# A change to a kernel

A Trainium2 kernel in Tile. Each change is traced through the code before it is run; then its result is given, and at the end why.

## The reference

~~~python
import jax, jax.numpy as jnp
from jax import lax
import numpy as np
D_MODEL = 1024
BATCH = 1
SEQ = 512
DEPTH = 1
GRID_W = 64
CTX_LEN = 256
N_HEADS = 4
D_KEY = D_MODEL // 2
D_VAL = D_MODEL
HEAD_K = D_KEY // N_HEADS
HEAD_V = D_VAL // N_HEADS
DECAY_RANK = 16
DECAY_TAU = 16.0
CHUNK = 64
D_CONV = D_MODEL
CONV_W = 3
D_FF = ((-(-8 * D_MODEL // 3)) + 255) // 256 * 256
EPS = 1e-6
IN_SPLITS = (D_KEY, D_KEY, D_VAL, D_VAL, 2 * DECAY_RANK, D_CONV, D_CONV, D_CONV, D_MODEL, D_MODEL)
N_IN = sum(IN_SPLITS)
kernel_name = "hybrid_gla_shortconv_dit_block"
def rmsnorm(x, g):
    xf = x.astype(jnp.float32)
    y = xf * lax.rsqrt(jnp.mean(xf * xf, axis=-1, keepdims=True) + EPS)
    return (y * g.astype(jnp.float32)).astype(x.dtype)
def modulate(h, shift, scale):
    return h * (1.0 + scale[:, None, :]) + shift[:, None, :]
def gla_chunked(q, k, v, log_a, s0):
    Bn, H, T, K = q.shape
    V = v.shape[-1]
    N = T // CHUNK
    f = lambda t: t.astype(jnp.float32).reshape(Bn, H, N, CHUNK, t.shape[-1])
    q, k, v, log_a = f(q), f(k), f(v), f(log_a)
    q = q * (K ** -0.5)
    b = jnp.cumsum(log_a, axis=3)
    b_mid = b[:, :, :, CHUNK // 2 - 1:CHUNK // 2, :]
    b_last = b[:, :, :, CHUNK - 1:, :]
    causal = jnp.tril(jnp.ones((CHUNK, CHUNK), dtype=bool))
    scores = jnp.einsum('bhnik,bhnjk->bhnij', q * jnp.exp(b - b_mid), k * jnp.exp(b_mid - b))
    scores = jnp.where(causal, scores, 0.0)
    o_intra = jnp.einsum('bhnij,bhnjv->bhniv', scores, v)
    kv = jnp.einsum('bhnjk,bhnjv->nbhkv', k * jnp.exp(b_last - b), v)
    decay = jnp.moveaxis(jnp.exp(b_last[:, :, :, 0, :]), 2, 0)
    def step(s, inp):
        d, kv_n = inp
        return d[..., None] * s + kv_n, s
    s_final, s_before = lax.scan(step, s0.astype(jnp.float32), (decay, kv))
    o_inter = jnp.einsum('bhnik,nbhkv->bhniv', q * jnp.exp(b), s_before)
    return (o_intra + o_inter).reshape(Bn, H, T, V), s_final
def gla_bidir(q, k, v, la_f, la_b, s0_f, s0_b):
    o_f, s_f = gla_chunked(q, k, v, la_f, s0_f)
    flip = lambda t: jnp.flip(t, axis=2)
    o_b, s_b = gla_chunked(flip(q), flip(k), flip(v), flip(la_b), s0_b)
    return o_f + flip(o_b), s_f, s_b
def project(h, w_in, w_dec_up, b_dec):
    Bn, T, _ = h.shape
    z = h @ w_in
    q, k, v, g, dd, cb, cc, ch, ga, gb = jnp.split(z, np.cumsum(IN_SPLITS)[:-1].tolist(), axis=-1)
    dd = dd.reshape(Bn, T, 2, DECAY_RANK)
    zd = jnp.einsum('btdr,drk->dbtk', dd, w_dec_up) + b_dec[:, None, None, :]
    log_a = jax.nn.log_sigmoid(zd.astype(jnp.float32)) / DECAY_TAU
    heads = lambda t, hd: t.reshape(Bn, T, N_HEADS, hd).transpose(0, 2, 1, 3)
    return (heads(q, HEAD_K), heads(k, HEAD_K), heads(v, HEAD_V), g,
            heads(log_a[0], HEAD_K), heads(log_a[1], HEAD_K), cb, cc, ch, ga, gb)
def seq_conv(u, w):
    pad = CONV_W // 2
    T = u.shape[1]
    up = jnp.pad(u, ((0, 0), (pad, pad), (0, 0)))
    y = up[:, 0:T] * w[0]
    for j in range(1, CONV_W):
        y = y + up[:, j:j + T] * w[j]
    return y
def merge_branches(o, g, cb, cc, ch, ga, gb, rows, g_head, w_gla_out, w_conv, w_conv_out, w_mix_out):
    Bn, H, T, V = o.shape
    o = rmsnorm(o, g_head).transpose(0, 2, 1, 3).reshape(Bn, T, H * V).astype(g.dtype)
    y_gla = (o * jax.nn.silu(g)) @ w_gla_out
    u = cc * ch
    if rows is None:
        uc = seq_conv(u, w_conv)
    else:
        uc = seq_conv(u.reshape(Bn * rows, T // rows, -1), w_conv).reshape(Bn, T, -1)
    y_conv = (cb * uc) @ w_conv_out
    merged = jax.nn.sigmoid(ga) * y_gla + jax.nn.sigmoid(gb) * y_conv
    return merged @ w_mix_out
def swiglu(h, w_in, w_out):
    a, b = jnp.split(h @ w_in, 2, axis=-1)
    return (jax.nn.silu(a) * b) @ w_out
def setup_inputs(seed: int = 0) -> dict:
    key = jax.random.key(seed)
    ks = jax.random.split(key, 20)
    nrm = lambda k, shape, s: jax.random.normal(k, shape, jnp.float32) * s
    return {
        "x": nrm(ks[0], (BATCH, SEQ, D_MODEL), 1.0),
        "c": nrm(ks[1], (BATCH, D_MODEL), 1.0),
        "ctx": nrm(ks[2], (BATCH, CTX_LEN, D_MODEL), 1.0),
        "c_ctx": nrm(ks[3], (D_MODEL,), 1.0),
        "w_ada": nrm(ks[4], (DEPTH, D_MODEL, 6 * D_MODEL), 0.5 * D_MODEL ** -0.5),
        "b_ada": nrm(ks[5], (DEPTH, 6 * D_MODEL), 0.01),
        "g_mix": 1.0 + nrm(ks[6], (DEPTH, D_MODEL), 0.02),
        "w_in": nrm(ks[7], (DEPTH, D_MODEL, N_IN), D_MODEL ** -0.5),
        "w_dec_up": nrm(ks[8], (DEPTH, 2, DECAY_RANK, D_KEY), DECAY_RANK ** -0.5),
        "b_dec": nrm(ks[9], (DEPTH, 2, D_KEY), 0.1),
        "g_head": 1.0 + nrm(ks[10], (DEPTH, HEAD_V), 0.02),
        "w_gla_out": nrm(ks[11], (DEPTH, D_VAL, D_MODEL), D_VAL ** -0.5),
        "w_conv": nrm(ks[12], (DEPTH, CONV_W, D_CONV), CONV_W ** -0.5),
        "w_conv_out": nrm(ks[13], (DEPTH, D_CONV, D_MODEL), D_CONV ** -0.5),
        "w_mix_out": nrm(ks[14], (DEPTH, D_MODEL, D_MODEL), D_MODEL ** -0.5),
        "g_ffn": 1.0 + nrm(ks[15], (DEPTH, D_MODEL), 0.02),
        "w_ffn_in": nrm(ks[16], (DEPTH, D_MODEL, 2 * D_FF), D_MODEL ** -0.5),
        "w_ffn_out": nrm(ks[17], (DEPTH, D_FF, D_MODEL), D_FF ** -0.5),
        "g_final": 1.0 + nrm(ks[18], (D_MODEL,), 0.02),
    }
def reference(x, c, ctx, c_ctx, w_ada, b_ada, g_mix, w_in, w_dec_up, b_dec, g_head, w_gla_out,
              w_conv, w_conv_out, w_mix_out, g_ffn, w_ffn_in, w_ffn_out, g_final):
    rows = x.shape[1] // GRID_W
    bc = ctx.shape[0]
    zeros_state = jnp.zeros((bc, N_HEADS, HEAD_K, HEAD_V), jnp.float32)
    for l in range(DEPTH):
        last = l == DEPTH - 1
        mod_lat = jnp.split(jax.nn.silu(c) @ w_ada[l] + b_ada[l], 6, axis=-1)
        mod_ctx = jnp.split(jax.nn.silu(c_ctx)[None, :] @ w_ada[l] + b_ada[l], 6, axis=-1)
        sh1, sc1, gt1, sh2, sc2, gt2 = mod_lat
        sh1c, sc1c, gt1c, sh2c, sc2c, gt2c = mod_ctx
        pl = project(modulate(rmsnorm(x, g_mix[l]), sh1, sc1), w_in[l], w_dec_up[l], b_dec[l])
        pc = project(modulate(rmsnorm(ctx, g_mix[l]), sh1c, sc1c), w_in[l], w_dec_up[l], b_dec[l])
        o_c, s_cf, s_cb = gla_bidir(pc[0], pc[1], pc[2], pc[4], pc[5], zeros_state, zeros_state)
        o_l, _, _ = gla_bidir(pl[0], pl[1], pl[2], pl[4], pl[5], s_cf, s_cb)
        mix_l = merge_branches(o_l, pl[3], pl[6], pl[7], pl[8], pl[9], pl[10], rows, g_head[l],
                               w_gla_out[l], w_conv[l], w_conv_out[l], w_mix_out[l])
        x = x + gt1[:, None, :] * mix_l
        if not last:
            mix_c = merge_branches(o_c, pc[3], pc[6], pc[7], pc[8], pc[9], pc[10], None, g_head[l],
                                   w_gla_out[l], w_conv[l], w_conv_out[l], w_mix_out[l])
            ctx = ctx + gt1c[:, None, :] * mix_c
        x = x + gt2[:, None, :] * swiglu(modulate(rmsnorm(x, g_ffn[l]), sh2, sc2), w_ffn_in[l], w_ffn_out[l])
        if not last:
            ctx = ctx + gt2c[:, None, :] * swiglu(modulate(rmsnorm(ctx, g_ffn[l]), sh2c, sc2c),
                                                  w_ffn_in[l], w_ffn_out[l])
    return rmsnorm(x, g_final)
_drawn_inputs = setup_inputs
def setup_inputs(seed=0):
    import zlib
    import numpy as np
    out = dict(_drawn_inputs(seed))
    spreads = {}
    factors = {'ctx': 14.554,
     'c_ctx': 22.611,
     'b_ada': 4.45,
     'g_mix': 6.622,
     'w_dec_up': 3.214,
     'b_dec': 64.0,
     'g_head': 176.717,
     'g_ffn': 64.0,
     'g_final': 23.818}
    for name, (base, spread) in spreads.items():
        noise = np.random.default_rng([zlib.crc32(name.encode()), seed]).standard_normal(out[name].shape)
        drawn = base * np.exp(spread * noise) if base else spread * noise
        out[name] = __import__('jax').numpy.asarray(drawn.astype(out[name].dtype))
    for name, factor in factors.items():
        out[name] = (out[name] * factor).astype(out[name].dtype)
    return out
~~~

## The kernel

This version passes the check below.

~~~python
from contextlib import ExitStack
import concourse.bass as bass
import concourse.tile as tile
from concourse import mybir
from concourse._compat import with_exitstack
from concourse.masks import make_identity
F32 = mybir.dt.float32
F32R = mybir.dt.float32r
BF16 = mybir.dt.bfloat16
U8 = mybir.dt.uint8
AF = mybir.ActivationFunctionType
ALU = mybir.AluOpType
PSUM = bass.MemoryType.PSUM
P = 128
D = 1024
KT = D // P
T = 512
TC = 256
NT = T // P
NC_ = TC // P
H = 4
HV = 256
CH = 64
DFF = 2816
FT = DFF // P
EPS = 1e-6
INV_TAU = 1.0 / 16.0
QSCALE = 128.0 ** -0.5
ORDER0 = "B 46 F0 4 kt0 2 F1 4 kv0 2 kt1 4 kv1 4 A 8 o 4 ot"
ORDER = "B 46 F0 4 kt0 2 F1 4 kv0 2 kt1 4 kv1 4 A 8 o 4 ot"
ORDER3 = "B 24 F0 4 kt0 2 F1 4 kv0 2 kt1 4 kv1 4 o 4 ot"
CQ, CK, CV, CG, CD = 0, 512, 1024, 2048, 3072
CCB, CCC, CCH, CGA, CGB = 3104, 4128, 5152, 6176, 7200
R_GM, R_GF, R_BA, R_GH, R_BD, R_WC, R_N = 0, 8, 16, 64, 66, 74, 98
@with_exitstack
def hybrid_block(ctx: ExitStack, tc: tile.TileContext, x, c, ctxt, c_ctx, w_ada, b_ada, g_mix, w_in,
                 w_dec_up, b_dec, g_head, w_gla_out, w_conv, w_conv_out, w_mix_out, g_ffn,
                 w_ffn_in, w_ffn_out, g_final, out):
    nc = tc.nc
    x, ctxt, out = x[0], ctxt[0], out[0]
    w_ada, w_in, w_gla_out, w_conv_out, w_mix_out = (w[0] for w in (w_ada, w_in, w_gla_out, w_conv_out, w_mix_out))
    w_ffn_in, w_ffn_out = w_ffn_in[0], w_ffn_out[0]
    cst = ctx.enter_context(tc.tile_pool(name="cst", bufs=1))
    wp = ctx.enter_context(tc.tile_pool(name="wp", bufs=3))
    up = ctx.enter_context(tc.tile_pool(name="up", bufs=1))
    sm = ctx.enter_context(tc.tile_pool(name="sm", bufs=4))
    ps = ctx.enter_context(tc.tile_pool(name="ps", bufs=8, space=PSUM))
    NU = 10
    NX = 29
    G3 = 4
    def u2(name, dt=F32, shape=(P, 512)):
        return up.tile(list(shape), dt, tag="u2", name=name, bufs=NU)
    def uv(name, dt=F32, shape=(P, 512)):
        return up.tile(list(shape), dt, tag="uv", name=name, bufs=6)
    def hbig(name):
        t = [up.tile([P, 4, T], F32R, tag="hb", name=f"{name}{i}", bufs=4) for i in range(4)]
        return t[:2], t[2:]
    def uh(name, dt=F32, shape=(P, 512)):
        return up.tile(list(shape), dt, tag="uh", name=name, bufs=8)
    def uo(name, dt=F32, shape=(P, 512)):
        return up.tile(list(shape), dt, tag="uo", name=name, bufs=8)
    def ux(name, dt=F32, shape=(P, 512)):
        return ep.tile(list(shape), dt, tag="ux", name=name, bufs=NX)
    def bank(name, shape=(P, 512)):
        return ps.tile(list(shape), F32, tag="ps", name=name, bufs=3)
    def gbank(name, shape=(P, 512)):
        return ps.tile(list(shape), F32, tag="pg", name=name, bufs=5)
    def f32(ap):
        return ap.bitcast(F32)
    def split(src, hi, lo):
        nc.scalar.copy(hi, src)
        nc.vector.tensor_sub(lo, src, f32(hi))
    def raw_unit(src, name):
        a, b = src.shape[0] // P, src.shape[1]
        r = wp.tile([P, a, b], F32, tag="raw", name=f"r_{name}", bufs=4)
        nc.sync.dma_start(r, src.rearrange("(a p) b -> p a b", p=P))
        return r
    def split_raw(r, name):
        shp = list(r.shape)
        hi = wp.tile(shp, F32R, tag="whi", name=f"h_{name}", bufs=4)
        lo = wp.tile(shp, F32R, tag="wlo", name=f"l_{name}", bufs=4)
        split(r, hi, lo)
        return hi, lo
    class Slab:
        def __init__(self, w, c0, n, name, k0=0, k1=KT):
            per = 1024 // n
            self.u = []
            for k in range(k0, k1, per):
                e = min(k + per, k1)
                hl = split_raw(raw_unit(w[k * P:e * P, c0:c0 + n], f"{name}_{k}"), f"{name}_{k}")
                self.u += [(hl, i) for i in range(e - k)]
            self.k0 = k0
        def at(self, k, cs):
            (hi, lo), i = self.u[k - self.k0]
            return hi[:, i, cs], lo[:, i, cs]
    pinned = [False]
    def pin(ins):
        if pinned[0]:
            tc.keep_in_program_order(ins)
    def mm(*a, **k):
        pin(nc.tensor.matmul(*a, **k))
    def tr(*a):
        pin(nc.tensor.transpose(*a))
    def mm3(o, a, b, start, stop):
        mm(o, a[0], b[0], start=start, stop=False)
        mm(o, a[0], b[1], start=False, stop=False)
        mm(o, a[1], b[0], start=False, stop=stop)
    def rstd_of(ss, n, width, name):
        r = sm.tile([P, n], F32, tag=f"rs{n}", name=f"rs_{name}")
        nc.scalar.activation(r, ss, AF.Sqrt, bias=eps, scale=1.0 / width)
        nc.vector.reciprocal(r, r)
        return r
    c_rows = cst.tile([16, P], F32, name="c_rows")
    nc.sync.dma_start(c_rows[0:8, :], c.rearrange("o (r f) -> (o r) f", f=P))
    nc.sync.dma_start(c_rows[8:16, :], c_ctx.rearrange("(r f) -> r f", f=P))
    w_ada_v = w_ada[:, :2 * D].rearrange("(q a p) (s f) -> q p a s f", q=2, p=P, s=2)
    def ada_load(f):
        us = []
        for q in range(2):
            u = wp.tile([P, 4, 2, P], F32, tag="raw", name=f"r_wa{f}_{q}", bufs=4)
            for s_ in range(2):
                nc.sync.dma_start(u[:, :, s_, :], w_ada_v[q][:, :, s_, f * P:(f + 1) * P])
            us.append(u)
        return us
    wa = {0: ada_load(0)}
    ident = cst.tile([P, P], F32, name="ident")
    make_identity(nc, ident)
    eps = cst.tile([P, 1], F32, name="eps")
    nc.vector.memset(eps, EPS)
    ones = cst.tile([P, P], F32, name="ones")
    nc.vector.memset(ones, 1.0)
    smask = cst.tile([P, TC + T], BF16, name="smask")
    nc.vector.memset(smask, 1.0)
    nc.vector.memset(smask.rearrange("p (n c) -> p n c", c=CH)[:, :, 0:1], 0.0)
    zeros = cst.tile([P, T], BF16, name="zeros")
    nc.vector.memset(zeros, 0.0)
    masks = []
    for d in range(2):
        m = u2(f"m{d}")
        s = 1 if d == 0 else -1
        nc.gpsimd.memset(m, 1.0)
        nc.gpsimd.affine_select(out=m[:, :P], in_=m[:, :P], compare_op=ALU.is_ge, fill=0.0, base=0,
                                pattern=[[s, P]], channel_multiplier=-s)
        mk = cst.tile([P, NT, P], U8, name=f"mask{d}")
        for s_ in range(NT):
            nc.vector.tensor_copy(mk[:, s_, :], m[:, :P])
        masks.append(mk)
    TP = []
    for d in range(2):
        t = cst.tile([P, NT, P], F32, name=f"TP{d}")
        nc.vector.memset(t, 0.0)
        TP.append(t)
    cps = bank("cps")
    nc.tensor.transpose(cps[:, :16], c_rows, ident[:16, :16])
    c2 = cst.tile([P, 16], F32, name="c2")
    silu_c = nc.scalar.activation(c2, cps[:, :16], AF.Silu)
    c2v = c2.rearrange("p (s k) -> p k s", s=2)
    vrow = u2("vrow")
    vec = cst.tile([P, R_N], F32, name="vec")
    def small_vectors():
        for r0, src in ((R_GM, g_mix), (R_GF, g_ffn), (R_BA, b_ada), (R_GH, g_head)):
            n = src.shape[1] // P
            nc.sync.dma_start(vrow[r0:r0 + n, :P], src.rearrange("o (r f) -> (o r) f", f=P))
        nc.sync.dma_start(vrow[R_BD:R_BD + 8, :P], b_dec[0].rearrange("d (r f) -> (d r) f", f=P))
        nc.sync.dma_start(vrow[R_WC:R_WC + 24, :P], w_conv[0].rearrange("d (r f) -> (d r) f", f=P))
        vps = bank("vps")
        nc.tensor.transpose(vps[:, :R_N], vrow[:R_N, :P], ident[:R_N, :R_N])
        nc.vector.tensor_copy(vec, vps[:, :R_N])
    hp = tc.alloc_tile_pool(name="hp", bufs=1)
    xsT = hp.tile([P, KT, T], F32, name="xsT")
    xcT = hp.tile([P, KT, TC], F32, name="xcT")
    def tokens(i):
        src, dst, j = (x, xsT, i) if i < NT else (ctxt, xcT, i - NT)
        xt = hp.tile([P, D], F32, tag="xt", name=f"xt{i}", bufs=6)
        nc.sync.dma_start(xt, src[j * P:(j + 1) * P, :])
        junk = hp.tile([P, D], F32, tag="jk", name=f"junk{i}", bufs=1)
        ss = sm.tile([P, 1], F32, tag="ss", name=f"ss{i}")
        nc.scalar.activation(junk, xt, AF.Square, accum_out=ss)
        r = rstd_of(ss, 1, D, f"x{i}")
        nc.vector.tensor_scalar_mul(xt, xt, r)
        for hh_ in range(2):
            tp = gbank(f"xtp{i}_{hh_}", (P, 4, P))
            for k in range(4):
                nc.tensor.transpose(tp[:, k, :], xt[:, (hh_ * 4 + k) * P:(hh_ * 4 + k + 1) * P], ident)
            if hh_ == 0:
                nc.scalar.copy(dst[:, :4, j * P:(j + 1) * P], tp)
            else:
                nc.vector.tensor_copy(dst[:, 4:, j * P:(j + 1) * P], tp)
    modT = cst.tile([P, KT, 2, 2], F32, name="modT")
    gs = cst.tile([P, KT, 2], F32, name="gs")
    rows = {}
    def ada_rows(f):
        rows[f] = gbank(f"ada{f}")
        for q in range(2):
            for k in range(4):
                nc.tensor.matmul(rows[f][0:2, :256], c2v[:, q * 4 + k, :], wa[f][q][:, k].rearrange("p s f -> p (s f)"),
                                 start=(q + k == 0), stop=(q == 1 and k == 3))
    hhi, hlo = hbig("h")
    h = [(hhi[k // 4][:, k % 4, :], hlo[k // 4][:, k % 4, :]) for k in range(KT)]
    hc = []
    def mod_split(src, f, j, hi, lo):
        g_, sh = gs[:, f, j:j + 1], modT[:, f, 0, j:j + 1]
        nc.scalar.activation(hi, src[:, f, :], AF.Identity, scale=g_, bias=sh)
        nc.vector.tensor_scalar(src[:, f, :], src[:, f, :], g_, sh, ALU.mult, ALU.add)
        nc.vector.tensor_sub(lo, src[:, f, :], f32(hi))
    def modulate(f):
        rsb = sm.tile([2, 256], F32, tag="adar", name=f"adar{f}", bufs=2)
        nc.vector.tensor_copy(rsb, rows[f][0:2, :256])
        cp = gbank(f"adac{f}")
        for s_ in range(2):
            nc.tensor.transpose(cp[:, 2 * s_:2 * s_ + 2], rsb[:, s_ * P:(s_ + 1) * P], ident[0:2, 0:2])
        nc.vector.tensor_tensor(modT[:, f], cp[:, 0:4].rearrange("p (s c) -> p s c", s=2),
                                vec[:, R_BA + f:R_BA + f + KT + 1:KT].unsqueeze(2).broadcast_to([P, 2, 2]), ALU.add)
        nc.vector.scalar_tensor_tensor(gs[:, f, :], modT[:, f, 1, :], 1.0,
                                       vec[:, R_GM + f:R_GM + f + 1].broadcast_to([P, 2]), ALU.add, ALU.mult)
        mod_split(xsT, f, 0, *h[f])
    def wdu_load():
        wraw = u2("wraw")
        whi_ = u2("wdhi", F32R)
        for d in range(2):
            for r in range(4):
                nc.sync.dma_start(wraw[d * 64 + r * 16:d * 64 + r * 16 + 16, :], w_dec_up[0, d])
        nc.vector.tensor_copy(whi_, wraw)
        for d in range(2):
            a = d * 64
            nc.vector.tensor_copy(wdu[a:a + 32, :], f32(whi_)[a:a + 32, :])
            nc.vector.tensor_sub(wdu[a + 32:a + 64, :], wraw[a + 32:a + 64, :], f32(whi_)[a + 32:a + 64, :])
    wdu = cst.tile([P, 512], F32R, name="wdu")
    ddT = cst.tile([P, TC + T], F32R, name="ddT")
    ada_rows(0)
    with tc.issue_after(silu_c.ins):
        tokens(0)
    tokens(1)
    wa[1] = ada_load(1)
    ada_rows(1)
    tokens(2)
    tokens(3)
    small_vectors()
    for f in range(2, KT):
        wa[f] = ada_load(f)
        ada_rows(f)
        modulate(f - 2)
        if f == 5:
            wdu_load()
    def proj(slab, j, name, rhs=None, lo=0, n=T, o=None):
        o = bank(name) if o is None else o
        for _ in proj_steps(slab, j, o, rhs, lo, n):
            pass
        return o
    def proj_steps(slab, j, o, rhs=None, lo=0, n=T):
        rhs = rhs or h
        for k in range(KT):
            if k:
                yield
            mm3(o[:, lo:lo + n], slab.at(k, slice(j * P, (j + 1) * P)),
                (rhs[k][0][:, lo:lo + n], rhs[k][1][:, lo:lo + n]), k == 0, k == KT - 1)
    def run(steps):
        for _ in steps:
            pass
    pr = [dict(v=[None] * (NC_ + NT)) for _ in range(H)]
    stv = [u2(f"st{i}", F32, (P, 4, P)) for i in range(2)]
    def v_slab(hd):
        n = HV + 32 if hd == 0 else HV
        units = []
        per = 1024 // n
        for k in range(0, KT, per):
            e = min(k + per, KT)
            r = wp.tile([P, e - k, n], F32, tag="raw", name=f"r_v{hd}_{k}", bufs=4)
            nc.sync.dma_start(r[:, :, :HV], w_in[k * P:e * P, CV + hd * HV:CV + (hd + 1) * HV].rearrange("(a p) b -> p a b", p=P))
            if hd == 0:
                nc.sync.dma_start(r[:, :, HV:], w_in[k * P:e * P, CD:CD + 32].rearrange("(a p) b -> p a b", p=P))
            hi, lo = split_raw(r, f"v{hd}_{k}")
            units += [(hi[:, i, :], lo[:, i, :]) for i in range(e - k)]
        pr[hd]["vw"] = units
    def kq_slab(hd):
        r = []
        for q in range(2):
            t = wp.tile([P, 4, 256], F32, tag="raw", name=f"r_kq{hd}_{q}", bufs=4)
            nc.sync.dma_start(t[:, :, 0:P], w_in[q * 512:(q + 1) * 512, CK + hd * P:CK + (hd + 1) * P].rearrange("(a p) b -> p a b", p=P))
            nc.sync.dma_start(t[:, :, P:], w_in[q * 512:(q + 1) * 512, CQ + hd * P:CQ + (hd + 1) * P].rearrange("(a p) b -> p a b", p=P))
            r.append(split_raw(t, f"kq{hd}_{q}"))
        kq = Slab.__new__(Slab)
        kq.u, kq.k0 = [(r[k // 4], k % 4) for k in range(KT)], 0
        pr[hd]["kq"] = kq
    def v_tile(hd, i):
        units = pr[hd]["vw"]
        n = HV + 32 if hd == 0 else HV
        if i % 2 == 0:
            pr[hd]["vt", i // 2] = uv(f"v{hd}_{i // 2}", F32, (P, 2, HV))
        o = bank(f"v{hd}_{i}")
        for k in range(KT):
            yield
            a = hc[k] if i < NC_ else h[k]
            j = (i if i < NC_ else i - NC_) * P
            mm3(o[:, :n], (a[0][:, j:j + P], a[1][:, j:j + P]), units[k], k == 0, k == KT - 1)
        t = pr[hd]["vt", i // 2][:, i % 2, :]
        if hd > 0 and i < 3:
            nc.vector.tensor_copy(t, o[:, :HV])
        else:
            nc.scalar.copy(t, o[:, :HV])
        pr[hd]["v"][i] = t
        if hd == 0:
            st = stv[i // 4][:, i % 4, :].rearrange("p (d m l r) -> p d m l r", d=2, m=2, l=2)
            ddr = o[:, HV:HV + 32].rearrange("p (d r) -> p d r", d=2)
            ddh = sm.tile([P, 2, 16], F32R, tag="ddh", name=f"ddh{i}", bufs=2)
            nc.vector.tensor_copy(ddh, ddr)
            for m in range(2):
                nc.vector.tensor_copy(st[:, :, m, 0, :], f32(ddh))
                nc.vector.tensor_sub(st[:, :, m, 1, :], ddr, f32(ddh))
    def k_tile(hd, ctx_):
        if "kT" not in pr[hd]:
            pr[hd]["kT"] = gp.tile([P, TC + T], F32, tag="kT", name=f"kT{hd}", bufs=2)
        kT = pr[hd]["kT"]
        if ctx_:
            o = bank(f"kc{hd}")
            yield
            yield from proj_steps(pr[hd]["kq"], 0, o, hc, 0, TC)
            nc.scalar.copy(kT[:, :TC], o[:, :TC])
        else:
            o = bank(f"kl{hd}")
            yield
            yield from proj_steps(pr[hd]["kq"], 0, o)
            nc.scalar.copy(kT[:, TC:], o)
    def q_tile(hd):
        o = bank(f"q{hd}")
        yield
        yield from proj_steps(pr[hd]["kq"], 1, o)
        pr[hd]["qT"] = gp.tile([P, T], F32, tag="qT", name=f"qT{hd}", bufs=2)
        nc.vector.tensor_scalar_mul(pr[hd]["qT"], o, QSCALE)
    def ddt(i):
        tp = gbank(f"ddt{i}")
        nc.tensor.transpose(tp[:, :P], stv[i // 4][:, i % 4, :], ident)
        nc.vector.tensor_copy(ddT[:, i * P:(i + 1) * P], tp[:, :P])
    v_slab(0)
    modulate(KT - 2)
    modulate(KT - 1)
    for i in range(NC_):
        tokens(NT + i)
    kq_slab(0)
    for i in range(NT):
        run(v_tile(0, NC_ + i))
        for f in range(4 * i - 4, 4 * i) if 0 < i < 3 else ():
            t = uh(f"hc{f}", F32R, (P, 2, TC))
            mod_split(xcT, f, 1, t[:, 0, :], t[:, 1, :])
            hc.append((t[:, 0, :], t[:, 1, :]))
    hp.release()
    gp = tc.alloc_tile_pool(name="gp", bufs=1)
    og = []
    for i in range(NC_):
        run(v_tile(0, i))
    run(k_tile(0, False))
    for i in range(NC_ + NT):
        ddt(i)
    def g3(name, bufs):
        return gp.tile([P, TC + T], F32, tag="g3", name=name, bufs=bufs)
    NCH, NLC, NS = (TC + T) // CH, T // CH, (TC + T) // P
    orders = [list(range(NS)), [1, 0] + list(range(NS - 1, NC_ - 1, -1))]
    def decays(hd):
        t1s, las, bs = [], [], []
        for d in range(2):
            bd = vec[:, R_BD + d * H + hd:R_BD + d * H + hd + 1]
            t1, la = g3(f"t1_{hd}{d}", G3), g3(f"la_{hd}{d}", G3)
            for (o0, n_) in ((0, TC), (TC, T)):
                z = gbank(f"z{hd}{d}{o0}")
                mm(z[:, :n_], wdu[d * 64:(d + 1) * 64, hd * P:(hd + 1) * P], ddT[d * 64:(d + 1) * 64, o0:o0 + n_],
                                 start=True, stop=True)
                nc.scalar.activation(t1[:, o0:o0 + n_], z[:, :n_], AF.Abs, bias=bd)
                nc.vector.tensor_scalar(la[:, o0:o0 + n_], z[:, :n_], bd, 0.0, ALU.add, ALU.min)
            nc.scalar.activation(t1, t1, AF.Exp, scale=-1.0)
            t1s.append(t1)
            las.append(la)
        for d in range(2):
            nc.scalar.activation(t1s[d], t1s[d], AF.Ln, bias=1.0)
            nc.vector.tensor_sub(las[d], t1s[d], las[d])
            b = g3(f"b_{hd}{d}", G3)
            if d == 0:
                nc.vector.tensor_tensor_scan(b, smask, las[d], 0.0, ALU.mult, ALU.add)
            else:
                nc.vector.tensor_tensor_scan(b[:, ::-1], smask, las[d][:, ::-1], 0.0, ALU.mult, ALU.add)
            bs.append(b)
        pr[hd]["b"] = bs
    def scaled(hd):
        kT, qT = pr[hd]["kT"], pr[hd]["qT"]
        pr[hd].update(parts=[], k2s=[], q2s=[], decs=[], kts=[None, None], states=[{}, {}])
        for d in range(2):
            b = pr[hd]["b"][d]
            if d == 0:
                mid, last, first_half, second_half = CH // 2 - 1, CH - 1, 0, 1
            else:
                mid, last, first_half, second_half = CH // 2, 0, 1, 0
            bc = b.rearrange("p (n c) -> p n c", c=CH)
            lat = bc[:, TC // CH:, :]
            X1 = gp.tile([P, NLC, CH], F32, tag="g2", name=f"X1_{hd}{d}", bufs=6)
            nc.vector.tensor_tensor(X1, lat, lat[:, :, mid:mid + 1].broadcast_to([P, NLC, CH]), ALU.subtract)
            k2 = g3(f"k2_{hd}{d}", G3)
            k2c = k2.rearrange("p (n c) -> p n c", c=CH)
            nc.vector.tensor_tensor(k2c, bc, bc[:, :, last:last + 1].broadcast_to([P, NCH, CH]), ALU.subtract)
            q1 = gp.tile([P, T], F32, tag="g2", name=f"q1_{hd}{d}", bufs=6)
            k1 = gp.tile([P, T], F32, tag="g2", name=f"k1_{hd}{d}", bufs=6)
            q2 = gp.tile([P, T], F32, tag="g2", name=f"q2_{hd}{d}", bufs=6)
            X1f = X1.rearrange("p n c -> p (n c)")
            nc.scalar.activation(q1, X1f, AF.Exp, scale=-INV_TAU)
            nc.scalar.activation(k1, X1f, AF.Exp, scale=INV_TAU)
            nc.scalar.activation(q2, b[:, TC:], AF.Exp, scale=-INV_TAU)
            nc.scalar.activation(k2, k2, AF.Exp, scale=INV_TAU)
            ed = sm.tile([P, NCH], F32, tag="ed", name=f"ed{hd}{d}")
            nc.scalar.activation(ed, bc[:, :, last], AF.Exp, scale=-INV_TAU)
            nc.vector.tensor_mul(q1, q1, qT)
            nc.vector.tensor_mul(k1, k1, kT[:, TC:])
            nc.vector.tensor_mul(q2, q2, qT)
            nc.vector.tensor_mul(k2, k2, kT)
            pr[hd]["parts"].append((q1, k1, q2, k2, ed, first_half, second_half))
    def scores(hd, d):
        q1, k1, q2, k2, ed, first_half, second_half = pr[hd]["parts"][d]
        F = gbank(f"F{hd}{d}", (P, NT, P))
        mm(F.rearrange("p s c -> p (s c)"), zeros[:, :P], zeros, start=True, stop=True)
        HC = CH // 2
        for s_ in range(NT):
            for c_ in range(2):
                for hf in range(2):
                    ko = c_ * CH + hf * HC
                    q0, q1_ = (c_ * CH, (c_ + 1) * CH) if hf == first_half else (ko, ko + HC)
                    mm(F[ko:ko + HC, s_, q0:q1_], k1[:, s_ * P + ko:s_ * P + ko + HC],
                                     q1[:, s_ * P + q0:s_ * P + q1_], start=True, stop=True)
            ko, qo = first_half * CH, second_half * CH
            mm(F[ko:ko + CH, s_, qo:qo + CH], k2[:, TC + s_ * P + ko:TC + s_ * P + ko + CH],
                             q2[:, s_ * P + qo:s_ * P + qo + CH], start=True, stop=True)
        nc.vector.copy_predicated(TP[d], masks[d], F)
        ed2 = ed.rearrange("p (s a) -> p s a", a=2)
        q2p = q2.rearrange("p (s a c) -> p s a c", a=2, c=CH)
        k2p = k2.rearrange("p (s a c) -> p s a c", a=2, c=CH)
        nc.vector.tensor_tensor(q2p[:, :, second_half, :], q2p[:, :, second_half, :],
                                ed2[:, NC_:, first_half:first_half + 1].broadcast_to([P, NT, CH]), ALU.mult)
        nc.vector.tensor_tensor(k2p[:, :, first_half, :], k2p[:, :, first_half, :],
                                ed2[:, :, second_half:second_half + 1].broadcast_to([P, NS, CH]), ALU.mult)
        dec = sm.tile([P, NS], F32, tag="dec", name=f"dec{hd}{d}")
        nc.vector.tensor_tensor(dec, ed2[:, :, 0], ed2[:, :, 1], ALU.mult)
        pr[hd]["q2s"].append(q2)
        pr[hd]["k2s"].append(k2)
        pr[hd]["decs"].append(dec)
    def keys(hd, d):
        kt = gp.tile([P, NS - 1, P], F32, tag="kt", name=f"kt{hd}{d}", bufs=2)
        for a, e in ((0, 2), (2, NS - 1)):
            tp = gbank(f"kt{hd}{d}{a}", (P, 4, P))
            for i in range(a, e):
                s_ = orders[d][i]
                tr(tp[:, i - a, :], pr[hd]["k2s"][d][:, s_ * P:(s_ + 1) * P], ident)
            nc.scalar.copy(kt[:, a:e, :], tp[:, :e - a, :])
        pr[hd]["kts"][d] = kt
    def recur(hd, d):
        v, kts, decs, states = (pr[hd][n] for n in ("v", "kts", "decs", "states"))
        S = None
        for i, s_ in enumerate(orders[d][:-1]):
            if i % 2 == 0:
                kv = gbank(f"kv{hd}{d}{s_}", (P, 2, HV))
            mm(kv[:, i % 2, :], kts[d][:, i, :], v[s_], start=True, stop=True)
            Sn = gp.tile([P, HV], F32, tag="S", name=f"S{hd}{d}{s_}", bufs=9)
            if S is None:
                nc.vector.tensor_copy(Sn, kv[:, i % 2, :])
            else:
                nc.vector.scalar_tensor_tensor(Sn, S, decs[d][:, s_:s_ + 1], kv[:, i % 2, :], ALU.mult, ALU.add)
            S = Sn
            states[d][orders[d][i + 1]] = S
    def outputs(hd):
        v, q2s, states = (pr[hd][n] for n in ("v", "q2s", "states"))
        pf = gp.tile([P, T], F32, tag="g2", name=f"pf{hd}", bufs=6)
        nc.vector.tensor_add(pf, TP[0].rearrange("p s c -> p (s c)"), TP[1].rearrange("p s c -> p (s c)"))
        ss = sm.tile([P, NT], F32, tag="sso", name=f"sso{hd}")
        ops = []
        for s_ in range(NT):
            sl = slice(s_ * P, (s_ + 1) * P)
            if s_ % 2 == 0:
                ob = gbank(f"o{hd}{s_}", (P, 2, HV))
            o = ob[:, s_ % 2, :]
            for lhs, rhs, first, last_ in ((q2s[0], states[0], True, False), (pf, None, False, False), (q2s[1], states[1], False, True)):
                mm(o, lhs[:, sl], v[NC_ + s_] if rhs is None else rhs[NC_ + s_], start=first, stop=last_)
            ops.append(o)
        for s_ in range(NT):
            junk = gp.tile([P, HV], F32, tag="junk", name=f"ju{hd}{s_}")
            nc.scalar.activation(junk, ops[s_], AF.Square, accum_out=ss[:, s_:s_ + 1])
        pr[hd]["o"] = ops, rstd_of(ss, NT, HV, f"o{hd}")
    def turned(hd):
        ops, r = pr[hd]["o"]
        ot = [gbank(f"ot{hd}{j}") for j in range(2)]
        for s_ in range(NT):
            on = gp.tile([P, HV], F32, tag="on", name=f"on{hd}{s_}", bufs=2)
            nc.scalar.mul(on, ops[s_], r[:, s_:s_ + 1])
            for j in range(2):
                tr(ot[j][:, s_ * P:(s_ + 1) * P], on[:, j * P:(j + 1) * P], ident)
        for j in range(2):
            t = uo(f"og{hd}{j}")
            nc.vector.tensor_scalar_mul(t, ot[j], vec[:, R_GH + j:R_GH + j + 1])
            og.append(t)
    mg = [None] * KT
    slabs = {}
    def g_tile(hd, j):
        if j == 0:
            slabs["g"] = Slab(w_in, CG + hd * HV, HV, f"g{hd}")
        o = bank(f"g{hd}_{j}")
        yield
        yield from proj_steps(slabs["g"], j, o)
        t = gp.tile([P, T], F32, tag="sg", name=f"sg{hd}_{j}", bufs=3)
        nc.scalar.activation(t, o, AF.Silu)
        nc.vector.tensor_mul(og[2 * hd + j], og[2 * hd + j], t)
    def gb_tile(p_, j):
        if j == 0:
            slabs["gb"] = Slab(w_in, CGB + p_ * 256, 256, f"gb{p_}")
        o = bank(f"gb{p_}{j}")
        yield
        yield from proj_steps(slabs["gb"], j, o)
        mg[2 * p_ + j] = uh(f"m{p_}{j}")
        nc.scalar.activation(mg[2 * p_ + j], o, AF.Sigmoid)
    def fills(hd):
        if hd + 1 < H:
            n_ = hd + 1
            for i in range(NC_ + NT):
                yield from v_tile(n_, i)
            if n_ + 1 < H:
                v_slab(n_ + 1)
            for t in (k_tile(n_, True), k_tile(n_, False), q_tile(n_)):
                yield from t
            if n_ + 1 < H:
                kq_slab(n_ + 1)
        else:
            for a in range(H - 1):
                for j in range(2):
                    yield from g_tile(a, j)
            for p_ in range(KT // 2):
                for j in range(2):
                    yield from gb_tile(p_, j)
    pinned[0] = True
    run(q_tile(0))
    v_slab(1)
    decays(0)
    run(k_tile(0, True))
    kq_slab(1)
    parts = dict(F0=lambda hd: scores(hd, 0), F1=lambda hd: scores(hd, 1), kt0=lambda hd: keys(hd, 0), kt1=lambda hd: keys(hd, 1),
                 kv0=lambda hd: recur(hd, 0), kv1=lambda hd: recur(hd, 1), o=outputs, ot=turned, B=scaled, A=lambda hd: decays(hd + 1))
    for hd in range(H):
        work = fills(hd)
        for p_ in ((ORDER0 if hd == 0 else ORDER) if hd + 1 < H else ORDER3).split():
            if p_ in parts:
                parts[p_](hd)
            else:
                for _ in range(int(p_)):
                    next(work, None)
        if hd + 1 < H:
            run(work)
    for j in range(2):
        run(g_tile(H - 1, j))
    run(work)
    pinned[0] = False
    gp.release()
    ep = ctx.enter_context(tc.tile_pool(name="ep", bufs=1))
    mod2 = cst.tile([P, KT], F32, name="mod2")
    gates = {}
    ada_todo = [(2, q) for q in range(4)] + [(3, q) for q in range(4)] + [(4, q) for q in range(4)] + [(5, q) for q in range(4)]
    ada_open = []
    def ada_tick():
        for m, q, acc in ada_open:
            o = gbank(f"ad{m}{q}")
            if m != 3:
                nc.tensor.matmul(o[:, :256], ones, acc, start=True, stop=True)
                g_ = gates[m][q // 2][:, (q % 2) * 256:(q % 2 + 1) * 256]
                nc.vector.tensor_add(g_, g_, o[:, :256])
            else:
                for j in range(2):
                    nc.tensor.matmul(o[:, 2 * j:2 * j + 2], acc[:, j * P:(j + 1) * P], ones[:, 0:2], start=True, stop=True)
                c_ = 2 * q
                nc.vector.tensor_tensor(mod2[:, c_:c_ + 2], o[:, 0:4].rearrange("p (f s) -> p f s", s=2)[:, :, 0],
                                        vec[:, R_BA + 24 + c_:R_BA + 24 + c_ + 2], ALU.add)
        ada_open.clear()
        if not ada_todo:
            return
        m, q = ada_todo.pop(0)
        if m != 3 and q == 0:
            gates[m] = [u2(f"gt{m}{i}") for i in range(2)]
            for i in range(2):
                nc.sync.dma_start(gates[m][i], b_ada[0, m * D + i * 512:m * D + (i + 1) * 512].partition_broadcast(P))
        acc = u2(f"acc{m}{q}", F32, (P, 256))
        for z in range(2):
            c0 = m * D + q * 256
            w_ = raw_unit(w_ada[z * 512:(z + 1) * 512, c0:c0 + 256], f"wa{m}{q}_{z}")
            for k in range(4):
                ck = c2[:, z * 4 + k:z * 4 + k + 1]
                if z + k == 0:
                    nc.vector.tensor_scalar_mul(acc, w_[:, k, :], ck)
                else:
                    nc.vector.scalar_tensor_tensor(acc, w_[:, k, :], ck, acc, ALU.mult, ALU.add)
        ada_open.append((m, q, acc))
    ROWS, GW = T // CH, 64
    cu = []
    for pr in range(KT // 2):
        ada_tick()
        sl_ = Slab(w_in, CCC + pr * 256, 256, f"cc{pr}")
        ccs = []
        for j in range(2):
            o = proj(sl_, j, f"cc{pr}{j}")
            t = ux(f"cc{pr}{j}")
            nc.scalar.copy(t, o)
            ccs.append(t)
        ada_tick()
        sl_ = Slab(w_in, CCH + pr * 256, 256, f"ch{pr}")
        ucs = []
        for j in range(2):
            ct = 2 * pr + j
            o = proj(sl_, j, f"ch{pr}{j}")
            t = ux(f"u{ct}", F32, (P, ROWS, GW))
            nc.vector.tensor_mul(t, o.rearrange("p (r w) -> p r w", w=GW), ccs[j].rearrange("p (r w) -> p r w", w=GW))
            uc = ux(f"uc{ct}", F32, (P, ROWS, GW))
            w_ = [vec[:, R_WC + i * KT + ct:R_WC + i * KT + ct + 1] for i in range(3)]
            nc.vector.tensor_scalar_mul(uc, t, w_[1])
            nc.vector.scalar_tensor_tensor(uc[:, :, 1:], t[:, :, :GW - 1], w_[0], uc[:, :, 1:], ALU.mult, ALU.add)
            nc.vector.scalar_tensor_tensor(uc[:, :, :GW - 1], t[:, :, 1:], w_[2], uc[:, :, :GW - 1], ALU.mult, ALU.add)
            ucs.append(uc)
        ada_tick()
        sl_ = Slab(w_in, CCB + pr * 256, 256, f"cb{pr}")
        for j in range(2):
            o = proj(sl_, j, f"cb{pr}{j}")
            t = ux(f"cbu{pr}{j}")
            nc.vector.tensor_mul(t, o, ucs[j].rearrange("p r w -> p (r w)"))
            hi, lo = ux(f"cuh{pr}{j}", F32R), ux(f"cul{pr}{j}", F32R)
            split(t, hi, lo)
            cu.append((hi, lo))
    for pr in range(KT // 2):
        ada_tick()
        sl_ = Slab(w_conv_out, pr * 256, 256, f"co{pr}")
        for j in range(2):
            o = proj(sl_, j, f"yc{pr}{j}", rhs=cu)
            nc.vector.tensor_mul(mg[2 * pr + j], o, mg[2 * pr + j])
    oghl = []
    for i, t in enumerate(og):
        mk = uv if i < 3 else ux
        hi, lo = mk(f"ogh{i}", F32R), mk(f"ogl{i}", F32R)
        split(t, hi, lo)
        oghl.append((hi, lo))
    me = []
    for pr in range(KT // 2):
        ada_tick()
        sl_ = Slab(w_in, CGA + pr * 256, 256, f"ga{pr}")
        sa = []
        for j in range(2):
            o = proj(sl_, j, f"ga{pr}{j}")
            t = ux(f"sa{pr}{j}")
            nc.scalar.activation(t, o, AF.Sigmoid)
            sa.append(t)
        sl_ = Slab(w_gla_out, pr * 256, 256, f"go{pr}")
        for j in range(2):
            i = 2 * pr + j
            o = proj(sl_, j, f"yg{pr}{j}", rhs=oghl)
            t = ux(f"yg{pr}{j}")
            nc.vector.tensor_mul(t, o, sa[j])
            nc.vector.tensor_add(t, t, mg[i])
            hi, lo = ux(f"meh{i}", F32R), ux(f"mel{i}", F32R)
            split(t, hi, lo)
            me.append((hi, lo))
    for i in range(2):
        gf = uo(f"gf{i}")
        nc.sync.dma_start(gf, g_ffn[0, i * 512:(i + 1) * 512].partition_broadcast(P))
        nc.vector.scalar_tensor_tensor(gates[4][i], gates[4][i], 1.0, gf, ALU.add, ALU.mult)
    x1 = []
    for t in range(NT):
        xt = [uo(f"x1_{t}{i}") for i in range(2)]
        for i in range(2):
            nc.sync.dma_start(xt[i], x[t * P:(t + 1) * P, i * 512:(i + 1) * 512])
        x1.append(xt)
    sso = cst.tile([P, NT, 2], F32, name="ssm")
    h2h, h2l = hbig("h2")
    h2 = [(h2h[k // 4][:, k % 4, :], h2l[k // 4][:, k % 4, :]) for k in range(KT)]
    xgs = {}
    def scale2(t):
        ss = sm.tile([P, 1], F32, tag="ss", name=f"s2_{t}")
        nc.vector.tensor_add(ss, sso[:, t, 0:1], sso[:, t, 1:2])
        r = rstd_of(ss, 1, D, f"f{t}")
        for q in range(2):
            xgs[t, q] = u2(f"xg{t}{q}")
            nc.vector.scalar_tensor_tensor(xgs[t, q], x1[t][q], r, gates[4][q], ALU.mult, ALU.mult)
    def turn2(t):
        for q in range(2):
            tp = bank(f"x1t{t}{q}", (P, 4, P))
            for k in range(4):
                nc.tensor.transpose(tp[:, k, :], xgs[t, q][:, k * P:(k + 1) * P], ident)
            tmp = u2(f"h2t{t}{q}", F32, (P, 4, P))
            for k in range(4):
                nc.scalar.activation(tmp[:, k, :], tp[:, k, :], AF.Identity, bias=mod2[:, 4 * q + k:4 * q + k + 1])
            split(tmp, h2h[q][:, :, t * P:(t + 1) * P], h2l[q][:, :, t * P:(t + 1) * P])
    for ch in range(2):
        sl_ = Slab(w_mix_out, ch * 512, 512, f"mx{ch}")
        for t in range(NT):
            o = bank(f"mx{ch}{t}")
            for k in range(KT):
                mm3(o, tuple(a[:, t * P:(t + 1) * P] for a in me[k]), sl_.at(k, slice(0, 512)), k == 0, k == KT - 1)
            tmp = u2(f"mt{ch}{t}")
            nc.vector.tensor_mul(tmp, o, gates[2][ch])
            nc.vector.tensor_add(x1[t][ch], x1[t][ch], tmp)
            nc.scalar.activation(tmp, x1[t][ch], AF.Square, accum_out=sso[:, t, ch:ch + 1])
            if ch == 1:
                scale2(t)
                if t > 0:
                    turn2(t - 1)
    act = []
    for pr in range(FT // 2):
        fa = Slab(w_ffn_in, pr * 256, 256, f"fa{pr}")
        fb = Slab(w_ffn_in, DFF + pr * 256, 256, f"fb{pr}")
        todo = [(fa, 0), (fa, 1), (fb, 0), (fb, 1)]
        if pr == 0:
            obs = [gbank(f"f{pr}{i}") for i in range(4)]
            for c0 in (0, 256):
                for i, ((sl_, j), o) in enumerate(zip(todo, obs)):
                    proj(sl_, j, "", rhs=h2, lo=c0, n=256, o=o)
                    if c0 == 0 and i == 1:
                        turn2(NT - 1)
        else:
            obs = [proj(sl_, j, f"f{pr}{i}", rhs=h2) for i, (sl_, j) in enumerate(todo)]
        for j in range(2):
            sil = u2(f"sil{pr}{j}")
            nc.scalar.activation(sil, obs[j], AF.Silu)
            nc.vector.tensor_mul(sil, sil, obs[2 + j])
            mk = ux if len(act) < 14 else (uh if len(act) < 18 else (uv if len(act) < 20 else u2))
            hi, lo = mk(f"ah{pr}{j}", F32R), mk(f"al{pr}{j}", F32R)
            split(sil, hi, lo)
            act.append((hi, lo))
    gfb = [u2(f"gfb{i}") for i in range(2)]
    for i in range(2):
        nc.sync.dma_start(gfb[i], g_final[i * 512:(i + 1) * 512].partition_broadcast(P))
    sso = cst.tile([P, NT, 2], F32, name="ssf")
    KL = 14
    for ch in range(2):
        sl_ = Slab(w_ffn_out, ch * 512, 512, f"fo{ch}", 0, FT)
        obs = [(gbank if (t + ch) % 2 else bank)(f"fo{ch}{t}") for t in range(NT)]
        steps = [(k, t) for k in range(KL) for t in range(NT)] + [(k, t) for t in range(NT) for k in range(KL, FT)]
        for k, t in steps:
            mm3(obs[t], tuple(a[:, t * P:(t + 1) * P] for a in act[k]), sl_.at(k, slice(0, 512)), k == 0, k == FT - 1)
        for t in range(NT):
            tmp = u2(f"ft{ch}{t}")
            nc.vector.tensor_mul(tmp, obs[t], gates[5][ch])
            nc.vector.tensor_add(x1[t][ch], x1[t][ch], tmp)
            nc.scalar.activation(tmp, x1[t][ch], AF.Square, accum_out=sso[:, t, ch:ch + 1])
            if ch == 0:
                nc.vector.tensor_mul(x1[t][0], x1[t][0], gfb[0])
            else:
                ss = sm.tile([P, 1], F32, tag="ss", name=f"sf{t}")
                nc.vector.tensor_add(ss, sso[:, t, 0:1], sso[:, t, 1:2])
                r = rstd_of(ss, 1, D, f"fin{t}")
                nc.scalar.mul(x1[t][0], x1[t][0], r)
                nc.vector.scalar_tensor_tensor(x1[t][1], x1[t][1], r, gfb[1], ALU.mult, ALU.mult)
                for i in range(2):
                    nc.sync.dma_start(out[t * P:(t + 1) * P, i * 512:(i + 1) * 512], x1[t][i])
_INS = ["x", "c", "ctx", "c_ctx", "w_ada", "b_ada", "g_mix", "w_in", "w_dec_up", "b_dec", "g_head", "w_gla_out",
        "w_conv", "w_conv_out", "w_mix_out", "g_ffn", "w_ffn_in", "w_ffn_out", "g_final"]
_OUTS = [((1, 512, 1024), "float32")]
def kernel(**inputs):
    import numpy as _np
    import concourse.bacc as _bacc
    import concourse.tile as _tile
    from concourse import mybir as _mybir
    from concourse.bass_utils import run_bass_kernel_spmd as _run
    nc = _bacc.Bacc("TRN2", target_bir_lowering=False, num_devices=1, dynamic_dma_scratch_size=1024)
    arrays, args = {}, []
    for name in _INS:
        a = _np.ascontiguousarray(inputs[name])
        arrays[f"in_{name}_dram"] = a
        args.append(nc.dram_tensor(f"in_{name}_dram", a.shape, _mybir.dt.from_np(a.dtype), kind="ExternalInput").ap())
    for i, (shape, dtype) in enumerate(_OUTS):
        dt = _mybir.dt.from_np(_np.dtype(dtype))
        args.append(nc.dram_tensor(f"out_{i}_dram", shape, dt, kind="ExternalOutput").ap())
    with _tile.TileContext(nc) as tc:
        hybrid_block(tc, *args)
    r = _run(nc, [arrays], core_ids=[0])
    return r.results[0]["out_0_dram"]
~~~

## The check

Each version is built for the chip and then run in the instruction-level simulator with its race detector on. The run must end, and the outputs must be finite and agree with the reference within bounds. A version can fail by a data race, a semaphore race, a deadlock, NaN or inf, wrong values, a read of memory that it has not written, or a refusal by the build. The simulator fills memory that was never written with NaN and refuses most reads of bytes that still belong to an earlier tile. Tile gives a tile its slot at its first write; tiles of one tag take their slots in the order in which the code first writes them, while other ready work may be reordered; a deadlock over slots is found when the kernel is built.

## Change 1, to the kernel above

~~~diff
--- before.py
+++ after.py
@@ -26,9 +26,9 @@
 EPS = 1e-6
 INV_TAU = 1.0 / 16.0
 QSCALE = 128.0 ** -0.5
-ORDER0 = "B 46 F0 4 kt0 2 F1 4 kv0 2 kt1 4 kv1 4 A 8 o 4 ot"
-ORDER = "B 46 F0 4 kt0 2 F1 4 kv0 2 kt1 4 kv1 4 A 8 o 4 ot"
-ORDER3 = "B 24 F0 4 kt0 2 F1 4 kv0 2 kt1 4 kv1 4 o 4 ot"
+ORDER0 = "B B B B B B 40 F0 4 kt0 6 F1 6 kv0 2 kt1 6 kv1 6 o 2 ot A A A A A"
+ORDER = "B B B B B B 40 F0 4 kt0 6 F1 6 kv0 2 kt1 6 kv1 6 o 2 ot A A A A A"
+ORDER3 = "B B B B B B 20 F0 4 kt0 3 F1 3 kv0 2 kt1 3 kv1 3 o 3 ot"
 CQ, CK, CV, CG, CD = 0, 512, 1024, 2048, 3072
 CCB, CCC, CCH, CGA, CGB = 3104, 4128, 5152, 6176, 7200
 R_GM, R_GF, R_BA, R_GH, R_BD, R_WC, R_N = 0, 8, 16, 64, 66, 74, 98
@@ -366,9 +366,12 @@
                                  start=True, stop=True)
                 nc.scalar.activation(t1[:, o0:o0 + n_], z[:, :n_], AF.Abs, bias=bd)
                 nc.vector.tensor_scalar(la[:, o0:o0 + n_], z[:, :n_], bd, 0.0, ALU.add, ALU.min)
-            nc.scalar.activation(t1, t1, AF.Exp, scale=-1.0)
             t1s.append(t1)
             las.append(la)
+            yield
+        for d in range(2):
+            nc.scalar.activation(t1s[d], t1s[d], AF.Exp, scale=-1.0)
+        yield
         for d in range(2):
             nc.scalar.activation(t1s[d], t1s[d], AF.Ln, bias=1.0)
             nc.vector.tensor_sub(las[d], t1s[d], las[d])
@@ -378,6 +381,8 @@
             else:
                 nc.vector.tensor_tensor_scan(b[:, ::-1], smask, las[d][:, ::-1], 0.0, ALU.mult, ALU.add)
             bs.append(b)
+            if d == 0:
+                yield
         pr[hd]["b"] = bs
     def scaled(hd):
         kT, qT = pr[hd]["kT"], pr[hd]["qT"]
@@ -405,11 +410,15 @@
             nc.scalar.activation(k2, k2, AF.Exp, scale=INV_TAU)
             ed = sm.tile([P, NCH], F32, tag="ed", name=f"ed{hd}{d}")
             nc.scalar.activation(ed, bc[:, :, last], AF.Exp, scale=-INV_TAU)
+            yield
             nc.vector.tensor_mul(q1, q1, qT)
             nc.vector.tensor_mul(k1, k1, kT[:, TC:])
+            yield
             nc.vector.tensor_mul(q2, q2, qT)
             nc.vector.tensor_mul(k2, k2, kT)
             pr[hd]["parts"].append((q1, k1, q2, k2, ed, first_half, second_half))
+            if d == 0:
+                yield
     def scores(hd, d):
         q1, k1, q2, k2, ed, first_half, second_half = pr[hd]["parts"][d]
         F = gbank(f"F{hd}{d}", (P, NT, P))
@@ -450,15 +459,14 @@
     def recur(hd, d):
         v, kts, decs, states = (pr[hd][n] for n in ("v", "kts", "decs", "states"))
         S = None
+        kv = [gbank(f"kv{hd}{d}{i}", (P, 2, HV)) for i in range(3)]
         for i, s_ in enumerate(orders[d][:-1]):
-            if i % 2 == 0:
-                kv = gbank(f"kv{hd}{d}{s_}", (P, 2, HV))
-            mm(kv[:, i % 2, :], kts[d][:, i, :], v[s_], start=True, stop=True)
+            mm(kv[i // 2][:, i % 2, :], kts[d][:, i, :], v[s_], start=True, stop=True)
             Sn = gp.tile([P, HV], F32, tag="S", name=f"S{hd}{d}{s_}", bufs=9)
             if S is None:
-                nc.vector.tensor_copy(Sn, kv[:, i % 2, :])
+                nc.vector.tensor_copy(Sn, kv[i // 2][:, i % 2, :])
             else:
-                nc.vector.scalar_tensor_tensor(Sn, S, decs[d][:, s_:s_ + 1], kv[:, i % 2, :], ALU.mult, ALU.add)
+                nc.vector.scalar_tensor_tensor(Sn, S, decs[d][:, s_:s_ + 1], kv[i // 2][:, i % 2, :], ALU.mult, ALU.add)
             S = Sn
             states[d][orders[d][i + 1]] = S
     def outputs(hd):
@@ -531,20 +539,24 @@
     pinned[0] = True
     run(q_tile(0))
     v_slab(1)
-    decays(0)
+    run(decays(0))
     run(k_tile(0, True))
     kq_slab(1)
     parts = dict(F0=lambda hd: scores(hd, 0), F1=lambda hd: scores(hd, 1), kt0=lambda hd: keys(hd, 0), kt1=lambda hd: keys(hd, 1),
-                 kv0=lambda hd: recur(hd, 0), kv1=lambda hd: recur(hd, 1), o=outputs, ot=turned, B=scaled, A=lambda hd: decays(hd + 1))
+                 kv0=lambda hd: recur(hd, 0), kv1=lambda hd: recur(hd, 1), o=outputs, ot=turned)
     for hd in range(H):
         work = fills(hd)
+        stage = dict(A=decays(hd + 1), B=scaled(hd))
         for p_ in ((ORDER0 if hd == 0 else ORDER) if hd + 1 < H else ORDER3).split():
             if p_ in parts:
                 parts[p_](hd)
+            elif p_ in stage:
+                next(stage[p_], None)
             else:
                 for _ in range(int(p_)):
                     next(work, None)
         if hd + 1 < H:
+            run(stage["A"])
             run(work)
     for j in range(2):
         run(g_tile(H - 1, j))
~~~

### Trace

1. The diff, in order.
 - `ORDER0`, `ORDER`, `ORDER3`: `B` becomes six tokens and `A` five, with `A` now after `ot`. The filler counts change.
 - `decays`: becomes a generator. The Exp on `t1` moves behind both directions' `z` work. Tags `g3` and `pg`, plus `pr[hd]["b"]`.
 - `scaled`: becomes a generator. Tags `g2`, `g3`, `ed`.
 - `recur`: three `kv` tiles are created up front and indexed by `i // 2`. Tag `pg`.
 - Driver: `run(decays(0))`, a `stage` dict, and `run(stage["A"])` before `run(work)`.

2. Do six `B` tokens finish `scaled`? For d=0 it yields after `ed`, after `k1`, and after `parts.append`. For d=1 it yields after `ed` and after `k1`. That is 5 yields, so the sixth `next` runs the last `q2`/`k2` multiplies and the second append. `scores(hd, 0)` and `scores(hd, 1)` then find `parts[0]` and `parts[1]` with every multiply already traced. No tile is read before its trace-order write.

3. Do five `A` tokens finish `decays`? The yields are after d=0's `z`, after d=1's `z`, after both Exps, and after the d=0 scan. That makes 4, so the fifth `next` does the d=1 Ln, sub and scan and then sets `pr[hd]["b"]`. The following `run(stage["A"])` finds it exhausted. In head 3, `decays(4)` is created but its body never starts, so no column beyond `vec`'s decay rows and no `pr[4]` is touched. The names `pr` and `hd` inside the bodies are safe: `hd` is a parameter, and `pr` is rebound only after the head loop.

4. `g3` has 4 slots. In `decays` the first writes are t1_0, la_0, t1_1, la_1, then b_0, b_1. Can b_0 get a slot? `nc.vector.tensor_sub(las[d], t1s[d], las[d])` is the last reader of t1_0, and it comes before the scan that writes b_0. For b_1, la_0 ended with the first scan and t1_1 ends with the second sub. Moving Exp adds no live tile. Each direction is still written by Abs, then Exp, then Ln.

5. Across heads on `g3`: b_0, b_1, k2_0 and k2_1 fill the four slots during `B`. The next head's t1_0, la_0, t1_1, la_1 come at `A`. By then both b tiles have passed the whole of `scaled`, and the k2 tiles have passed `kt0` and `kt1`, whose transposes are their last readers. All four slots come free without waiting on anything later in PE order, so moving `A` later only relaxes this.

6. `g2` has 6 slots. The writes in `scaled` are X1_0, q1_0, k1_0, q2_0, X1_1, q1_1, k1_1, q2_1. X1_0 is dead after the k1_0 Exp, so k1_1 finds a slot. With q1_0, k1_0, q2_0, X1_1, q1_1 and k1_1 held, is q2_1 stuck? X1_1's last reader is the k1_1 Exp, placed before the q2_1 Exp, so its slot serves. `pf` comes after both `scores`, when the q1 and k1 tiles are dead.

7. `recur`: with five sources, i=0,1 use kv[0] halves 0 and 1; i=2,3 use kv[1]; i=4 uses kv[2] half 0. Does creating three tiles early reserve three of five `pg` banks? A slot is taken at first write, and the first writes stay at i=0, 2 and 4, the same order as before. Even all three live at once would fit beside the other finished `pg` tiles. Each half is written by one start/stop matmul and read by vector after it. The Trainium skill's PSUM page says a `first_mm` clears the bank's bits but not its data, so half 1's start leaves half 0's finished value intact. The `S` count (10 written, 9 slots) is helped by the first S dying at the second update; that is unchanged.

8. `pg` around `o`/`ot`: two `ob` banks plus two `ot` banks make 4 of 5. Then `z` asks for four. The first fits the fifth bank. Later ones wait for `ob`, freed by the `nc.scalar.mul` reads, or `ot`, freed by `tensor_scalar_mul`. Both were traced earlier and depend only on earlier work, the transposes included. The PE pin places the z matmuls after those transposes, so no cycle forms.

9. Fillers for heads 0 to 2: `v_tile` yields 8 times for each of 6 tiles, 48 in all. k_ctx, k_lat and q give 8 each, for a total of 72. The tokens give 40+4+6+6+2+6+6+2 = 72, so the last q matmul triple and `kq_slab` wait for `run(work)`. The suspended q accumulation sits in a `ps` bank while z uses `pg`, so its bits are untouched. `pr[hd]["qT"]`, `kT` and all `v` are complete before the next iteration. `v_slab(n_+1)` fires at step 49, now between `kt0` and `F1`; its two `whi` slots come from the v units of `n_`, all consumed by then. `uv` needs 3+3 of 6, and `kT`/`qT` need 2 of 2.

10. Head 3: the tokens give 20+4+3+3+2+3+3+3 = 44. Tiles 0 to 4 of g take 40, and tile (2,1) is left suspended before k=3. Then `run(g_tile(H - 1, j))` overwrites `slabs["g"]`. Does the resumed tile read head 3's weights? `yield from proj_steps(slabs["g"], j, o)` evaluated its argument at step 42, so it holds the g2 slab object. Both g2 units stay live (k=3 needs unit 0, k=4..7 unit 1), and g3's two units make 4 of 4 `whi`, taking g1's slots. `raw` is freed by the splits.

11. In that span the open g2_1 bank occupies one of 3 `ps` banks. g3_0 and g3_1 use the others and drain through Silu without needing the suspended tile. `og[6]` and `og[7]` exist since `turned(3)`. `gb` follows in `run(work)`, and its `uh` tiles need only the dead `hc` tiles.

12. Forecast: every generator is exhausted where its results are consumed, and no tag gains a live tile. The riskiest new access is the resumed g(2,1) tile with five k-steps left, closed by the slab object bound in `yield from proj_steps(slabs["g"], j, o)` and by the 2+2 fit in `whi`. A pass is expected.

Verdict before the run: it passes the check (chance of passing: 92 in 100).

### Result

The version gave wrong values.

~~~text
output 0 (1, 512, 1024): relative error 5.310e-01 (under 2e-2 is asked for); farthest at (0, 374, 256): -124.81596374511719 for 42.50809860229492
~~~

## Trying a fix

The message reports output 0 at relative error 5.310e-01, farthest at (0, 374, 256); it names no tile. The new `ORDER3` fillers give 20+4+3+3+2+3+3+3 = 41 steps, not the 44 of step 10. Each `g_tile` yields eight times, so step 41 stops (2,1) at its bare `yield`, before `proj_steps(slabs["g"], j, o)` is evaluated. `run(g_tile(H - 1, j))` then replaces `slabs["g"]` with head 3's slab, and the resumed tile multiplies `og[5]` by a gate from head 3's weights. The old counts gave 48, past that lookup. A repair has to bind the slab before suspension; doing so in `g_tile` keeps the new order and holds for any count. `gb_tile` has the same late lookup and is mended likewise.

~~~diff
--- before.py
+++ after.py
@@ -505,7 +505,8 @@
         if j == 0:
             slabs["g"] = Slab(w_in, CG + hd * HV, HV, f"g{hd}")
+        slab = slabs["g"]
         o = bank(f"g{hd}_{j}")
         yield
-        yield from proj_steps(slabs["g"], j, o)
+        yield from proj_steps(slab, j, o)
         t = gp.tile([P, T], F32, tag="sg", name=f"sg{hd}_{j}", bufs=3)
         nc.scalar.activation(t, o, AF.Silu)
@@ -514,7 +515,8 @@
         if j == 0:
             slabs["gb"] = Slab(w_in, CGB + p_ * 256, 256, f"gb{p_}")
+        slab = slabs["gb"]
         o = bank(f"gb{p_}{j}")
         yield
-        yield from proj_steps(slabs["gb"], j, o)
+        yield from proj_steps(slab, j, o)
         mg[2 * p_ + j] = uh(f"m{p_}{j}")
         nc.scalar.activation(mg[2 * p_ + j], o, AF.Sigmoid)
~~~

Tile (2,1) now keeps head 2's slab across the switch. The new load is that both g2 units stay live until after head 3's two tiles: 2+2 fills the four `whi` and four `wlo` slots, with g1's units already consumed. The `gb` slab follows the resumed tile's matmuls, so no slot cycle appears. A second value fault hidden by this one is possible, but the other step counts recount correctly. Chance of passing: 94 in 100.

The patched version passed the check.

The run confirms that binding the slab before the `yield` in `g_tile` cures the fault; the patched version was not run on a chip. The order and counts of the change are kept. "holds for any count" is false: at 40 steps the stop falls inside tile (2,0), so (2,1) would still bind head 3's slab. Keying `slabs` by head would close that, and would cure the fault even with the lookup after the `yield`, so "A repair has to bind the slab before suspension" is too strict. The `gb_tile` hunk was not tested alone, and no driver call rebinds its key.

## Why change 1 failed

The rule comes from Python: a subscript in a generator body is evaluated when that line is reached, while a value already passed to `proj_steps` stays bound. In the passing kernel the stop after 48 steps fell before the last k-step of tile (2,1), so its slab was already held. A chip would compute the same wrong gate, since the emitted matmuls name the wrong operand.

The trace in hindsight. Step 10 failed, though it asked the right question. It wrote "The tokens give 20+4+3+3+2+3+3+3 = 44" and said that the argument was evaluated "at step 42", a step that the tokens never reach. Adding the token string again and reading the bare `yield` above `yield from proj_steps(slabs["g"], j, o)` would have shown the rebinding before the run.

Step 11 repeats the error when it treats the tile as already accumulating in its bank. Step 12 closes the riskiest access with the same false binding and also counts "five k-steps left" when all eight remained. The sum of 72 for heads 0 to 2 in step 9 is correct. The patched version's pass showed no second fault.

To carry over. When a change alters how many steps a generator is advanced before other code reassigns state it shares, recount the steps and find the exact yield where it stops. A dictionary lookup after that yield sees the new value, while one already passed as an argument keeps the old.
